# A change to a kernel

A Trainium2 kernel in Tile. Each change is traced through the code before it is run; then its result is given, and at the end why.

## The inputs

From the reference program:

~~~python
D_MODEL = 2048
BATCH = 1
SEQ = 256
DEPTH = 1
N_MIXERS = 3
D_FF = 4 * D_MODEL
D_PLE = 256
NORM_EPS = 1e-6
LN_EPS = 1e-5
NEG = -1e30
NSA_HEADS = 16
NSA_KV_HEADS = 4
NSA_HPG = NSA_HEADS // NSA_KV_HEADS
NSA_HEAD_DIM = D_MODEL // NSA_HEADS
NSA_CMP_LEN = 32
NSA_CMP_STRIDE = 16
NSA_CMP_HIDDEN = NSA_HEAD_DIM
NSA_SEL_LEN = 64
NSA_SEL_TOPK = 16
NSA_SEL_LOCAL = 2
NSA_WINDOW = 512
NSA_Q_BLOCK = 32
NSA_FORCE = 1e9
NSA_IN_WIDTH = NSA_HEADS * NSA_HEAD_DIM + 6 * NSA_KV_HEADS * NSA_HEAD_DIM + 3 * NSA_HEADS
CONV_WIDTH = 31
CONV_INNER = D_MODEL
GLA_HEADS = 4
GLA_DK = D_MODEL // 2 // GLA_HEADS
GLA_DV = D_MODEL // GLA_HEADS
GLA_GATE_RANK = 16
GLA_GATE_NORM = 16.0
GLA_CHUNK = 64
GLA_IN_WIDTH = 2 * GLA_HEADS * GLA_DK + 2 * GLA_HEADS * GLA_DV + GLA_GATE_RANK
N_MIXERS_2 = 4
HEAD_DIM = 64
N_HEADS = D_MODEL // HEAD_DIM
N_KV_HEADS = N_HEADS // 4
GQA_GROUP = N_HEADS // N_KV_HEADS
WINDOW = 128
Q_BLOCK = 128
DIFF_HEADS = D_MODEL // (2 * HEAD_DIM)
def setup_inputs(seed=0):
    out = dict(first_inputs(seed))
    for name, value in second_inputs(seed + 1).items():
        if name != "x":
            out[name + "_2"] = value
    return out
def setup_inputs(seed=0):
    import zlib
    import numpy as np
    out = dict(_drawn_inputs(seed))
    spreads = {}
    factors = {'norm_mix': 6.166,
     'norm_ffn': 9.225,
     'norm_ple': 200.0,
     'nsa_cmp_pos_k': 22.749,
     'nsa_cmp_pos_v': 35.265,
     'swa_sinks_2': 3.333,
     'p': 8.0,
     'ple_w_proj': 8.0,
     'ple_w_gate': 8.0}
    for name, (base, spread) in spreads.items():
        noise = np.random.default_rng([zlib.crc32(name.encode()), seed]).standard_normal(out[name].shape)
        drawn = base * np.exp(spread * noise) if base else spread * noise
        out[name] = __import__('jax').numpy.asarray(drawn.astype(out[name].dtype))
    for name, factor in factors.items():
        out[name] = (out[name] * factor).astype(out[name].dtype)
    return out
~~~

## The kernel

This version passes the check below. Parts that the changes do not touch are left out, as marked.

~~~python
import contextlib
import math
import numpy as np
import concourse.bass as bass
from concourse import mybir
F32 = mybir.dt.float32
F32R = mybir.dt.float32r
AF = mybir.ActivationFunctionType
ALU = mybir.AluOpType
P = 128
S = 256
D = 2048
KD = D // P
NEG = -1e30
EPS = 1e-6
G = 4
CMP_L = 32
CMP_STRIDE = 16
N_CMP = 15
NSA_SCALE = 128 ** -0.5
SWA_HEADS = 32
SWA_SCALE = 0.125
BUCKETS = 32
BANDP = 384
COPIES = 32
NFF1 = 64
NFF2 = 44
QUART = NFF2 // 4
COLS = 512
NG = D // COLS
UNIT = 8
LOOK = 3
W_RAW = 3
W_SPLIT = 4
WARM = 9
ALIGN = 256
SHIFT = 16
V_MIX, V_FFN, V_PLE, V_FIN = 0, 16, 32, 48
V_G2 = 64
V_CONV = 128
V_POSK = V_CONV + 3 * 88
V_POSV = V_POSK + CMP_L
V_SINK = V_POSV + CMP_L
V_W2K = V_SINK + 64
V_W2V = V_W2K + P
NV = V_W2V + P
C_ID, C_ONE = 0, 128
C_MASK = 256
C_CMASK = 512
C_CVALID = 544
C_FOLD = 576
NC_ = 640
def _m_major(w):
    k, m = w.shape
    return w.reshape(k // P, P, m // P, P).transpose(2, 0, 1, 3).reshape(-1, P, P)
def _g_major(w):
    k, m = w.shape
    return w.reshape(k // P, P, m // COLS, COLS // P, P).transpose(2, 0, 3, 1, 4).reshape(-1, P, P)
def _swa_order():
    cols = []
    for t in range(16):
        j, i = divmod(t, 4)
        for h in (8 * j + i, 8 * j + 4 + i):
            cols.extend(range(64 * h, 64 * h + 64))
    return np.asarray(cols)
def _pair_heads():
    return [8 * (u // 2) + 2 * (u % 2) + 4 * h + n for u in range(8) for h in range(2) for n in range(2)]
def _conv_tiles(q):
    return [(i, NFF2 + i) for i in range(q * QUART, (q + 1) * QUART)]
class _Parts(list):
    def __init__(self, held):
        self.held = held
    def add(self, held, *parts):
        for b in parts:
            assert len(b) % UNIT == 0
            self.append(b)
            self.held.extend([held] * (len(b) // UNIT))
def _stream(a):
    held = []
    out = _Parts(held)
    w = a["nsa_w_in"][0]
    kv = {n: w[:, 2048 + 512 * i : 2560 + 512 * i] for i, n in enumerate(("kc", "vc", "ks", "vs", "kw", "vw"))}
    out.add(0, _g_major(kv["vs"]), _g_major(kv["vw"]))
    gates = np.zeros((KD, P, P), np.float32)
    gates[:, :, :48] = w[:, 5120:5168].reshape(KD, P, 48)
    out.add(1, gates)
    tiles = [_m_major(kv[n]).reshape(G, KD, P, P) for n in ("kc", "vc", "ks", "kw")]
    q = _m_major(w[:, :2048]).reshape(4 * G, KD, P, P)
    w1k, w1v = (a[f"nsa_cmp_w1_{n}"][0].reshape(4, CMP_L // 4, P, P) for n in "kv")
    out.add(1, *tiles[0])
    for c in range(4):
# ... lines 92 to 109 left out
    out.add(0, np.concatenate([gate, proj], axis=1).reshape(-1, P, P))
# ... lines 111 to 118 left out
    def ups(pairs):
        return up[:, :, [m for pair in pairs for m in pair]]
# ... lines 121 to 134 left out
def _cols(v):
    return v.reshape(-1, P).T
def _vectors(a):
    out = np.empty((P, NV), np.float32)
    for at, name in ((V_MIX, "norm_mix"), (V_FFN, "norm_ffn"), (V_PLE, "norm_ple")):
# ... lines 140 to 145 left out
    heads = [h for t in range(16) for h in (8 * (t // 4) + t % 4,) * 2 + (8 * (t // 4) + 4 + t % 4,) * 2]
# ... lines 147 to 150 left out
def _rows(a):
    return np.stack([a["norm_final"], a["norm_g_2"][0, 1], a["norm_g_2"][0, 3]])
def _constants():
# ... lines 154 to 156 left out
    c[:, C_FOLD : C_FOLD + 64] = np.tile(np.eye(64), (2, 1))
# ... lines 158 to 172 left out
    band[bucket, np.arange(BANDP)] = 1.0 / SWA_SCALE
    band[:, BANDP:] = np.where(seen, 0.0, NEG)[None, :]
    return c, band
class Weights:
    def __init__(self, nc, pool, src, blocks, held):
        self.nc, self.pool, self.src, self.held = nc, pool, src, held
        self.n, self.units = src.shape[0], -(-blocks // UNIT)
        self.at = self.n_dma = self.n_split = 0
        self.raw, self.both = {}, {}
    def load(self, upto, between=None):
        while self.n_dma < min(upto, self.n):
            c = self.n_dma
            t = self.pool.tile([P, 16 * P], F32, tag="w_raw", name=f"w_raw{c}", bufs=W_RAW)
            half = UNIT * P
            if c < W_RAW:
                for n in range(2):
                    s = slice(n * half, (n + 1) * half)
                    between(2 * c + n)
                    for s in (slice(0, half // 2), slice(half // 2, half)) if c + n == 0 else (s,):
                        self.nc.sync.dma_start(t[:, s], self.src[c][:, s])
            else:
                self.nc.sync.dma_start(t, self.src[c])
            self.raw[c] = t
            self.n_dma += 1
    def split(self, upto):
        nc = self.nc
        while self.n_split < min(upto, self.units):
            u = self.n_split
            self.load(u // 2 + 1)
            raw = self.raw[u // 2][:, (u % 2) * UNIT * P : (u % 2 + 1) * UNIT * P]
            both = self.pool.tile([P, 2 * UNIT * P + ALIGN // 4], F32R, tag="w_split", name=f"w_split{u}",
                                  bufs=W_SPLIT)
            at, step = (SHIFT, UNIT * P + ALIGN // 4) if self.held[u] else (0, UNIT * P)
            hi, lo = both[:, at : at + UNIT * P], both[:, step : step + UNIT * P]
            half = UNIT * P // 2
            for c in (slice(0, half), slice(half, 2 * half)) if u == 0 else (slice(0, 2 * half),):
                nc.scalar.activation(hi[:, c], raw[:, c], AF.Copy)
                nc.vector.tensor_tensor(lo[:, c], raw[:, c], hi[:, c].bitcast(F32), op=ALU.subtract)
            self.both[u] = both, hi, lo
            self.n_split += 1
            if u % 2:
                self.raw.pop(u // 2)
                self.load(u // 2 + 1 + W_RAW)
    def next(self, n):
        u, o = divmod(self.at, UNIT)
        assert o + n <= UNIT
        if o == 0:
            self.split(u + 1 + LOOK)
            self.both.pop(u - 1, None)
        self.at += n
        return u, slice(o * P, (o + n) * P)
    def take(self, n=1):
        u, s = self.next(n)
        _, hi, lo = self.both[u]
        return hi[:, s], lo[:, s]
    def take_both(self):
        u, s = self.next(1)
        assert not self.held[u]
        return self.both[u][0][:, : 2 * UNIT * P].rearrange("p (a n) -> p a n", a=2)[:, :, s]
class Program:
    def __init__(self, tc, ins, out, blocks, held):
        self.tc, self.nc, self.ins, self.out, self.blocks, self.held = tc, tc.nc, ins, out, blocks, held
        self.uid = 0
    def tile(self, pool, shape, dtype, tag, bufs=1):
        self.uid += 1
        return pool.tile(shape, dtype, tag=tag, name=f"{tag}_{self.uid}", bufs=bufs)
    def pad(self, pool, size):
        self.tile(pool, [P, size // 4], F32, f"pad{self.uid}")
    def tmp(self, tag, bufs=2, shape=(P, S), dtype=F32):
        return self.tile(self.base, list(shape), dtype, tag, bufs)
    def ps_mm(self):
        return self.tile(self.psum, [P, 512], F32, "mm", 2)
    def ps_att(self):
        return self.tile(self.psum, [P, 512], F32, "att", 6)
    def slot(self, i, dtype):
        pool = self.base if i < 16 else self.pool_y if i < 24 else self.pool_z
        return self.tile(pool, [P, 512], dtype, f"slot{i}")
    def vec(self, col):
        return self.vecs[:, col : col + 1]
    def mm(self, ps, xs):
        nc, n = self.nc, len(xs)
        for i, x in enumerate(xs):
            hi, lo = self.w.take()
            nc.tensor.matmul(ps, lhsT=hi, rhs=x, start=i == 0, stop=False)
            nc.tensor.matmul(ps[:, S:], lhsT=lo, rhs=x[:, :S], start=False, stop=i == n - 1)
    def mm_beside(self, xs):
        nc, n = self.nc, len(xs)
        tiles = [self.ps_mm(), self.ps_mm(), self.ps_att(), self.ps_att()]
        for k, x in enumerate(xs):
            for ps in tiles:
                hi, lo = self.w.take()
                nc.tensor.matmul(ps, lhsT=hi, rhs=x, start=k == 0, stop=False)
                nc.tensor.matmul(ps[:, S:], lhsT=lo, rhs=x[:, :S], start=False, stop=k == n - 1)
        return tiles
    def mm_rows(self, ps, xs, first=True, last=True):
        nc, n = self.nc, len(xs)
        for i, x in enumerate(xs):
            hi, lo = self.w.take(4)
            for b in range(2):
                xh, xl = x[:, b * P : (b + 1) * P], x[:, S + b * P : S + (b + 1) * P]
                nc.tensor.matmul(ps[b], lhsT=xh, rhs=hi, start=first and i == 0, stop=False)
                nc.tensor.matmul(ps[b], lhsT=xh, rhs=lo, start=False, stop=False)
                nc.tensor.matmul(ps[b], lhsT=xl, rhs=hi, start=False, stop=last and i == n - 1)
    def mm_rows_last(self, ps, xs):
        nc, n = self.nc, W_SPLIT * UNIT // 4
        self.mm_rows(ps, xs[:-n], True, False)
        w = [self.w.take(4) for _ in range(n)]
        for b in range(2):
            for i, (x, (hi, lo)) in enumerate(zip(xs[-n:], w)):
                xh, xl = x[:, b * P : (b + 1) * P], x[:, S + b * P : S + (b + 1) * P]
                nc.tensor.matmul(ps[b], lhsT=xh, rhs=hi, start=False, stop=False)
                nc.tensor.matmul(ps[b], lhsT=xh, rhs=lo, start=False, stop=False)
                nc.tensor.matmul(ps[b], lhsT=xl, rhs=hi, start=False, stop=i == n - 1)
            yield b
    def total(self, ps, out=None):
        nc = self.nc
        t = self.tmp("t", 3)
        nc.scalar.activation(t, ps[:, S : 2 * S], AF.Copy)
        z = self.tmp("z", 3) if out is None else out
        nc.vector.tensor_tensor(z, ps[:, :S], t, op=ALU.add)
        return z
    def split(self, hi, lo, src, gain=None):
        nc = self.nc
        if gain is None:
            nc.scalar.activation(hi, src, AF.Copy)
            nc.vector.tensor_tensor(lo, src, hi.bitcast(F32), op=ALU.subtract)
        else:
            self.last_split = nc.scalar.activation(hi, src, AF.Copy, scale=gain)
            self.last_low = nc.vector.scalar_tensor_tensor(lo, src, gain, hi.bitcast(F32), op0=ALU.mult,
                                                           op1=ALU.subtract)
    def split512(self, dst, src, gain=None):
        self.split(dst[:, :S], dst[:, S : 2 * S], src, gain)
    def add_square(self, acc, src, first):
        nc = self.nc
        if first:
            nc.gpsimd.tensor_tensor(acc, src, src, op=ALU.mult)
        else:
            sq = self.tile(self.x_pool, [P, S], F32, "sq", 2)
            nc.gpsimd.tensor_tensor(sq, src, src, op=ALU.mult)
            nc.gpsimd.tensor_tensor(acc, acc, sq, op=ALU.add)
    def mean_square(self, acc):
        nc = self.nc
        ps = self.ps_att()
        for b in range(2):
            nc.tensor.matmul(ps[:, 2 * b : 2 * b + 2], lhsT=acc[:, b * P : (b + 1) * P],
                             rhs=self.ones[:, :2], start=True, stop=True)
        v = self.tmp("ms", 4, (P, 2))
        nc.vector.tensor_scalar(v, ps[:, 0:4:2], 1.0 / D, EPS, op0=ALU.mult, op1=ALU.add)
        return v
    def row_squares(self, acc, src):
        junk = self.tile(self.base, [P, COLS], F32, "junk")
        self.nc.scalar.activation(junk, src, AF.Square, accum_out=acc)
    def row_mean(self, acc, eps=EPS):
        nc, n = self.nc, acc.shape[1]
        v = self.tmp("sum", 4, (P, n))
        nc.vector.tensor_reduce(v, acc, axis=mybir.AxisListType.X, op=ALU.add)
        m = self.tmp("ms", 4, (P, n))
        if eps is None:
            nc.vector.tensor_scalar(m, v, 1.0 / D, None, op0=ALU.mult)
            return m
        nc.vector.tensor_scalar(m, v, 1.0 / D, eps, op0=ALU.mult, op1=ALU.add)
        return m, v
    def ready_sqrt(self, acc):
        self.nc.scalar.activation(self.tmp("rdy", 1, (P, 1)), acc, AF.Sqrt)
    def rsqrt(self, ve, v=None):
        nc, n = self.nc, ve.shape[1]
        y = self.tmp("rs_y", 2, (P, n))
        if v is None:
            nc.scalar.activation(y, ve, AF.Sqrt)
        else:
            nc.scalar.activation(y, v, AF.Sqrt, scale=1.0 / D, bias=self.eps)
        r = self.tmp("rs_r", 2, (P, n))
        nc.vector.reciprocal(r, y)
        a = self.tmp("rs_a", 2, (P, n))
        nc.vector.tensor_tensor(a, r, r, op=ALU.mult)
        nc.vector.tensor_tensor(a, a, ve, op=ALU.mult)
        nc.vector.tensor_scalar(a, a, -0.5, 1.5, op0=ALU.mult, op1=ALU.add)
        out = self.tmp("rs_o", 4, (P, n))
        nc.vector.tensor_tensor(out, r, a, op=ALU.mult)
        return out
    def columns(self, rows, g, at, gain, alone=False):
        nc = self.nc
        out = []
        n = 1 if alone else 2
        for k0 in range(0, 4, n):
            ps = self.ps_att() if alone else self.ps_mm()
            for kk in range(n):
                for b in range(2):
                    c = kk * S + b * P
                    nc.tensor.transpose(ps[:, c : c + P], rows[b][:, (k0 + kk) * P : (k0 + kk + 1) * P], self.ident)
            for kk in range(n):
                k = 4 * g + k0 + kk
                x = self.slot(at + k, F32R)
                self.split512(x, ps[:, kk * S : (kk + 1) * S], self.vec(gain + k))
                out.append(x)
        return out
    def spread(self, col, tag):
        nc = self.nc
        diag = self.tmp("diag", 1, (P, 2, P))
        for b in range(2):
            nc.vector.tensor_scalar(diag[:, b], self.ident, col[:, b : b + 1], None, op0=ALU.mult)
        ps = self.ps_att()
        nc.tensor.matmul(ps[:, :S], lhsT=self.ones, rhs=diag.rearrange("p b t -> p (b t)"), start=True, stop=True)
        out = self.tmp(tag, 1)
        nc.scalar.activation(out, ps[:, :S], AF.Copy)
        return out
    def build(self):
        tc, nc, ins = self.tc, self.nc, self.ins
        self.base = tc.alloc_tile_pool(name="base", bufs=1)
        self.psum = tc.alloc_tile_pool(name="psum", bufs=1, space=bass.MemoryType.PSUM)
        self.dram = tc.alloc_tile_pool(name="dram", bufs=1, space=bass.MemoryType.DRAM)
        self.pad(self.base, 64)
        self.w = Weights(nc, self.base, ins["w"], self.blocks, self.held)
        self.vecs = self.tile(self.base, [P, NV], F32, "vecs")
        cst = self.tile(self.base, [P, NC_], F32, "cst")
        self.ident = cst[:, C_ID : C_ID + P]
# ... lines 389 to 393 left out
        self.eps = self.tile(self.base, [P, 1], F32, "eps")
        nc.vector.memset(self.eps, EPS)
        nc.scalar.dma_start(self.vecs[:, :KD], ins["vec"][:, :KD])
        self.x_pool = x_pool = tc.alloc_tile_pool(name="x0", bufs=1, side="right")
        x0 = [self.tile(x_pool, [P, 2, S], F32, f"x{i}") for i in range(KD // 2)]
        def load_x(i):
            nc.sync.dma_start(x0[i], ins["x"][:, 2 * i : 2 * i + 2])
        self.w.load(W_RAW, load_x)
        for i in range(2 * W_RAW, KD // 2):
            load_x(i)
        nc.scalar.dma_start(cst, ins["cst"])
        nc.scalar.dma_start(self.vecs[:, KD:], ins["vec"][:, KD:])
        idle = self.tile(x_pool, [P, COLS], F32R, "idle")
        nc.vector.memset(idle.bitcast(F32), 0.0)
        ps = self.ps_mm()
        for i in range(WARM):
            nc.tensor.matmul(ps, lhsT=idle[:, :P], rhs=idle, start=True, stop=True)
        xs = []
        acc = self.tile(x_pool, [P, S], F32, "acc")
        self.ps_vs = [self.ps_att(), self.ps_att()]
        for k in range(KD):
            src = x0[k // 2][:, k % 2]
            if k % 2 == 0:
                self.w.split(k // 2 + 1)
            x = self.slot(k, F32R)
            self.split512(x, src, self.vec(V_MIX + k))
            self.add_square(acc, src, k == 0)
            xs.append(x)
            self.mm_rows(self.ps_vs, [x], k == 0, k == KD - 1)
        self.pad(self.base, 96)
        self.nsa(xs, acc)
        self.ffn()
# ... lines 426 to 428 left out
        for pool in (self.pool_z, self.pool_y, self.dram, self.psum, self.base):
            pool.release()
        assert self.w.at == self.blocks
    def band_bias(self):
        nc, ins = self.nc, self.ins
        pool = self.tc.alloc_tile_pool(name="band", bufs=1)
        table = self.tile(pool, [BUCKETS, SWA_HEADS], F32, "table")
        hot = self.tile(pool, [BUCKETS, 2 * BANDP], F32, "hot")
        nc.sync.dma_start(table, ins["table"])
        nc.sync.dma_start(hot, ins["band"])
        ps = self.ps_att()
        nc.tensor.matmul(ps[:SWA_HEADS, :BANDP], lhsT=table, rhs=hot[:, :BANDP], start=True, stop=True)
        rows = self.tile(pool, [SWA_HEADS, BANDP], F32, "rows")
        nc.vector.tensor_tensor(rows, ps[:SWA_HEADS, :BANDP], hot[:, BANDP:], op=ALU.add)
        self.band = self.tile(self.dram, [SWA_HEADS, COPIES, BANDP], F32, "bandd")
        for c in range(0, COPIES, 16):
            nc.sync.dma_start(self.band[:, c : c + 16], rows[:, None, :].to_broadcast([SWA_HEADS, 16, BANDP]))
        pool.release()
    def nsa(self, xs, acc):
        tc, nc = self.tc, self.nc
        kv_pool = pool = tc.alloc_tile_pool(name="nsa", bufs=1)
        vhi, vlo, ps_v = {}, {}, {}
        for name in ("s", "w"):
            vhi[name] = self.tile(pool, [P, 2, 512], F32R, f"vhi_{name}")
            vlo[name] = self.tile(pool, [P, 2, 512], F32R, f"vlo_{name}")
            if name == "s":
                ps_v[name] = self.ps_vs
            else:
                ps_v[name] = [self.ps_att(), self.ps_att()]
                self.mm_rows(ps_v[name], xs)
        rc = self.rsqrt(self.mean_square(acc))
        rb = self.spread(rc, "rb")
        self.x_pool.release()
        for name in ("s", "w"):
            for b in range(2):
                self.split(vhi[name][:, b], vlo[name][:, b], ps_v[name][b], rc[:, b : b + 1])
        ps = self.ps_mm()
        self.mm(ps, xs)
        z = self.total(ps)
        ps = self.ps_att()
        for b in range(2):
            nc.tensor.transpose(ps[:, b * P : b * P + 48], z[:48, b * P : (b + 1) * P], self.ident[:48, :48])
        gates = self.tile(pool, [P, 2, 16, 3], F32, "gates")
# ... lines 472 to 475 left out
        def project(out):
            ps = self.ps_mm()
            self.mm(ps, xs)
            z = self.total(ps)
            if out is None:
                out = self.tile(kv_pool, [P, S], F32, "pz", 2)
            nc.gpsimd.tensor_tensor(out, z, rb, op=ALU.mult)
            return out
        kh, kl, qs, qf = {}, {}, {}, {}
        def key(g, r):
            if r == 0:
                kh[g] = self.tile(kv_pool, [P, 2, 2, P], F32R, "kh", 2)
                kl[g] = self.tile(kv_pool, [P, 2, 2, P], F32R, "kl", 2)
            z = project(None).rearrange("p (b t) -> p b t", b=2)
            self.split(kh[g][:, :, r], kl[g][:, :, r], z)
        def query(h):
            qs[h] = self.tile(kv_pool, [P, 512], F32R, "q", 4)
            qf[h] = self.tile(kv_pool, [P, S], F32, "qf", 4)
            self.split512(qs[h], project(qf[h]))
        cpool = tc.alloc_tile_pool(name="cmp", bufs=1, side="right")
        kc = self.tile(pool, [P, G, 16], F32, "kc")
        vc = self.tile(pool, [48, G, P], F32R, "vc")
        raw = {}
        for name in ("k", "v"):
            raw[name] = self.tile(cpool, [P, G, S], F32, f"raw_{name}")
        for g in range(G):
            project(raw["k"][:, g])
        ck = self.compress(cpool, "k", raw["k"], V_POSK, kc, vc)
        for g in range(G):
            project(raw["v"][:, g])
            next(ck)
        cv = self.compress(cpool, "v", raw["v"], V_POSV, kc, vc)
        for f, i in ((lambda r: key(0, r), 0), (lambda r: key(0, r), 1), (query, 0), (query, 1)):
            f(i)
            next(cv)
        self.pad(cpool, ALIGN - 32)
        cpool.release()
        o_pool = tc.alloc_tile_pool(name="nsa_o", bufs=1, side="right")
        o = [self.tile(o_pool, [P, 2, 512], F32R, f"o{i}") for i in range(8)]
        self.pad(o_pool, ALIGN - 32)
        pool = tc.alloc_tile_pool(name="att", bufs=1)
        pc = self.tile(pool, [P, 4, 48], F32R, "pc")
        sm, pt = {}, {}
        def scores(i):
            g = i // 2
            k_h, k_l = kh[g].rearrange("p b r t -> p (b r t)"), kl[g].rearrange("p b r t -> p (b r t)")
            ps0, ps1 = self.ps_att(), [self.ps_att(), self.ps_att()]
            for h in range(2):
                q = qs[2 * i + h]
                for b in range(2):
                    dst = ps0[:, h * S : (h + 1) * S] if b == 0 else ps1[h]
                    n = S if b == 0 else 512
                    qh, ql = q[:, b * P : (b + 1) * P], q[:, S + b * P : S + (b + 1) * P]
                    nc.tensor.matmul(dst, lhsT=qh, rhs=k_h[:, :n], start=True, stop=False)
                    nc.tensor.matmul(dst, lhsT=qh, rhs=k_l[:, :n], start=False, stop=False)
                    nc.tensor.matmul(dst, lhsT=ql, rhs=k_h[:, :n], start=False, stop=True)
            psc = self.ps_att()
            for b in range(2):
                for h in range(2):
                    dst = psc[:, 16 * (2 * b + h) : 16 * (2 * b + h) + 16]
                    nc.tensor.matmul(dst, lhsT=qf[2 * i + h][:, b * P : (b + 1) * P], rhs=kc[:, g],
                                     start=True, stop=True)
            for h in range(2):
                qs.pop(2 * i + h), qf.pop(2 * i + h)
            p0 = self.tile(pool, [P, 2, 2, P], F32, "p0")
            p1 = [self.tile(pool, [P, 2, 2, P], F32, f"p1{h}") for h in range(2)]
# ... lines 542 to 581 left out
        def flip(i):
            p0, p1 = sm.pop(i)
            banks = []
            for r in range(2):
                t = self.ps_att()
                for h in range(2):
                    nc.tensor.transpose(t[:, h * S : h * S + P], p0[:, h, r], self.ident)
                    nc.tensor.transpose(t[:, h * S + P : (h + 1) * S], p1[h][:, 0, r], self.ident)
                banks.append((t, P, 512))
            t = self.ps_att()
            for r in range(2):
                for h in range(2):
                    at = r * S + h * P
                    nc.tensor.transpose(t[:, at : at + P], p1[h][:, 1, r], self.ident)
            banks.append((t, P, 512))
            t = self.ps_att()
            for h in range(2):
                for b in range(2):
                    at = h * S + b * P
                    nc.tensor.transpose(t[:48, at : at + P], pc[:, 2 * b + h].bitcast(F32), self.ident)
            ct = self.tile(pool, [48, 512], F32R, "pth3")
            nc.scalar.activation(ct, t[:48], AF.Copy)
            out = []
            for n, (t, rows, cols) in enumerate(banks):
                hi = self.tile(pool, [rows, cols], F32R, f"pth{n}")
                lo = self.tile(pool, [rows, cols], F32R, f"ptl{n}")
                self.split(hi, lo, t[:rows, :cols])
                out.append((hi, lo))
            pt[i] = out + [ct]
# ... lines 611 to 617 left out
            def add(dst, vh, vl, ph, pl):
                nonlocal first
                nc.tensor.matmul(dst, lhsT=vh, rhs=ph, start=first, stop=False)
                nc.tensor.matmul(dst, lhsT=vh, rhs=pl, start=False, stop=False)
                nc.tensor.matmul(dst, lhsT=vl, rhs=ph, start=False, stop=False)
                first = False
# ... lines 624 to 633 left out
        step = 0
        def after():
            nonlocal step
            for f, i in todo.pop(step, []):
                f(i)
            step += 1
        for g in range(G):
# ... lines 641 to 644 left out
            for h in range(4 * g, 4 * g + 4):
                if h > 1:
                    query(h)
                if h % 2:
                    todo.setdefault(step + 1, []).append((scores, h // 2))
                    todo.setdefault(step + 3, []).insert(0, (flip, h // 2))
                    todo.setdefault(step + 4, []).append((values, h // 2))
                after()
        heads = [o[h // 2][:, h % 2] for h in range(16)]
        ps = [self.ps_mm(), self.ps_mm()]
        for h in range(0, 12, 3):
            self.mm_rows(ps, heads[h : h + 3], h == 0, False)
            after()
        assert not todo
        pool.release()
        kv_pool.release()
        self.pool_y = tc.alloc_tile_pool(name="slots_y", bufs=1)
        self.hres = [[self.slot(16 + NG * b + g, F32) for g in range(NG)] for b in range(2)]
        for g in range(NG):
            for b in range(2):
                nc.sync.dma_start(self.hres[b][g], self.ins["xn"][:, b, g * COLS : (g + 1) * COLS])
        self.acc = self.tmp("racc", 2, (P, 2, NG))
        self.xs = []
        for g in range(NG):
            if g == 0:
                self.mm_rows(ps, heads[12:], False, True)
            else:
                ps = [self.ps_att(), self.ps_att()]
                self.mm_rows(ps, heads)
            for b in range(2):
                h = self.hres[b][g]
# ... lines 676 to 679 left out
    def compress(self, pool, name, raw, pos, kc, vc):
        nc = self.nc
        ps = self.ps_att()
        for c in range(4):
            blk = self.tile(pool, [P, 8, G, 16], F32, "blk", 2)
            nc.gpsimd.memset(blk[:, :, :, N_CMP:], 0.0)
            for g in range(G):
                src = bass.AP(tensor=raw.tensor, offset=raw[:, g, 8 * c : 8 * c + 1].offset,
                              ap=[list(raw.ap[0]), [1, 8], [CMP_STRIDE, N_CMP]])
                nc.gpsimd.tensor_tensor(
                    blk[:, :, g, :N_CMP], src,
                    self.vecs[:, pos + 8 * c : pos + 8 * c + 8, None].to_broadcast([P, 8, N_CMP]), op=ALU.add)
            parts = self.tile(pool, [P, 8, 2, 64], F32R, "blkr", 2)
            self.split(parts[:, :, 0], parts[:, :, 1], blk.rearrange("p l g n -> p l (g n)"))
            for l in range(8):
                nc.tensor.matmul(ps[:, : 2 * P], lhsT=parts[:, l].rearrange("p a n -> p (a n)"),
                                 rhs=self.w.take_both(), start=c + l == 0, stop=c == 3 and l == 7)
            if c < 3:
                yield
        t = self.tile(pool, [P, P], F32, "cz")
        nc.scalar.activation(t, ps[:, P : 2 * P], AF.Copy)
        nc.vector.tensor_tensor(t, ps[:, :P], t, op=ALU.add)
        ps = self.ps_att()
        nc.tensor.matmul(ps[:, :64], lhsT=t, rhs=self.fold, start=True, stop=True)
        h = self.tile(pool, [P, G, 16], F32, f"ch_{name}")
        nc.scalar.activation(h.rearrange("p g n -> p (g n)"), ps[:, :64], AF.Silu)
        ps = self.ps_att()
        if name == "k":
            nc.tensor.matmul(ps[:, :64], lhsT=self.vecs[:, V_W2K : V_W2K + P], rhs=h.rearrange("p g n -> p (g n)"),
                             start=True, stop=True)
            nc.scalar.activation(kc.rearrange("p g n -> p (g n)"), ps[:, :64], AF.Copy)
        else:
            h3 = self.tile(pool, [P, G, 3, 16], F32, "ch3")
            nc.vector.tensor_copy(h3, h[:, :, None, :].to_broadcast([P, G, 3, 16]))
            for g in range(G):
                nc.tensor.matmul(ps[:48, g * P : (g + 1) * P], lhsT=h3[:, g].rearrange("p a n -> p (a n)"),
# ... lines 716 to 721 left out
    def ffn(self):
        tc, nc, xs, hres = self.tc, self.nc, self.xs, self.hres
        pool = tc.alloc_tile_pool(name="ffn", bufs=1)
        r2 = self.tmp("r2", 1, (P, 2))
        nc.vector.reciprocal(r2, self.row_mean(self.acc)[0])
        self.acc = self.tmp("racc", 2, (P, 2, NG))
        self.xs = []
        half = NFF1 // 2
        for part in range(2):
            hs = []
            beside = self.mm_beside(xs) if part == 0 else []
            for m in range(half):
                if m < len(beside):
                    ps = beside[m]
                else:
                    ps = self.ps_mm()
                    self.mm(ps, xs)
                z = self.total(ps)
                h = self.tile(pool, [P, S], F32, "hz", 2)
                nc.vector.scalar_tensor_tensor(h, z, 0.0, z, op0=ALU.max, op1=ALU.mult)
                hr = self.tile(pool, [P, 512], F32R, f"h{m}")
                self.split512(hr, h)
                hs.append(hr)
            if part == 0:
                self.band_bias()
            for g in range(NG):
                ps = [self.ps_att(), self.ps_att()]
                self.mm_rows(ps, hs)
                for b in range(2):
                    h = hres[b][g]
                    nc.vector.scalar_tensor_tensor(h, ps[b], r2[:, b : b + 1], h, op0=ALU.mult, op1=ALU.add)
                    if part == 1:
                        self.row_squares(self.acc[:, b, g : g + 1], h)
                if part == 1:
                    self.xs += self.columns([hres[b][g] for b in range(2)], g, 0, V_PLE)
        pool.release()
    def ple(self):
        tc, nc, xs, hres = self.tc, self.nc, self.xs, self.hres
        self.pool_z = tc.alloc_tile_pool(name="slots_z", bufs=1)
        pool = tc.alloc_tile_pool(name="ple", bufs=1)
        pin = self.tile(pool, [P, 2, S], F32, "pin")
        nc.sync.dma_start(pin, self.ins["p"])
        gain = self.tile(pool, [P, D], F32, "gain")
        nc.sync.dma_start(gain, self.ins["rows"][0:1].to_broadcast([P, D]))
        pr = [self.tile(pool, [P, 512], F32R, f"pr{k}") for k in range(2)]
# ... lines 767 to 769 left out
        self.acc = self.tmp("racc", 2, (P, 2, NG))
        self.acc2 = self.tmp("racc2", 1, (P, 2, NG))
        self.xs = []
        for g in range(NG):
# ... lines 774 to 777 left out
            for b in range(2):
                h = hres[b][g]
                sg = self.tile(pool, [P, COLS], F32, "sg", 2)
# ... lines 781 to 788 left out
    def swa(self):
        tc, nc, xs, hres = self.tc, self.nc, self.xs, self.hres
        pool = tc.alloc_tile_pool(name="swa", bufs=1)
        nsink = self.tile(pool, [P, 64], F32, "nsink")
        nc.scalar.activation(nsink, self.vecs[:, V_SINK : V_SINK + 64], AF.Copy, scale=-1.0)
        vh = self.tile(pool, [P, 2, 4, 192], F32R, "vh")
        vl = self.tile(pool, [P, 2, 4, 192], F32R, "vl")
        for t in (vh, vl):
            nc.gpsimd.memset(t[:, :, :, 64:128].bitcast(F32), 0.0)
        ps_v = [self.ps_att(), self.ps_att()]
# ... lines 799 to 805 left out
        nc.vector.tensor_tensor(rc, r4, self.rsqrt(v5), op=ALU.mult)
        rb = self.spread(rc, "rb")
        kt = [self.tile(pool, [P, 512], F32R, f"kt{j}") for j in range(4)]
# ... lines 809 to 820 left out
        def scores(t):
            j = t // 4
            if t % 2 == 0:
                both = self.tile(pool, [P, 2, 2, S], F32, "bias", 2)
                size = COPIES * BANDP
                for n in range(0, P, COPIES):
                    src = bass.AP(tensor=self.band.tensor, offset=self.band.offset + 2 * t * size + P - 1 - n,
                                  ap=[[BANDP - 1, COPIES], [size, 4], [1, S]])
                    nc.sync.dma_start(both[n : n + COPIES].rearrange("p h t k -> p (h t) k"), src)
                biases[t // 2] = both
            bias = biases[t // 2][:, :, t % 2]
            q = qs.pop(t)
            p = self.tile(pool, [P, 2, 384], F32, "p", 2)
            top = self.tmp("top", 2, (P, 4))
            den = self.tmp("den", 2, (P, 4))
            parts = []
            for h in range(2):
                ps = self.ps_att()
                rows = slice(64 * h, 64 * h + 64)
                for b in range(2):
                    n = P * (b + 1)
                    dst = ps[:, b * P : b * P + n]
                    qh, ql = q[rows, b * P : (b + 1) * P], q[rows, S + b * P : S + (b + 1) * P]
                    k_h, k_l = kt[j][rows, :n], kt[j][rows, S : S + n]
                    nc.tensor.matmul(dst, lhsT=qh, rhs=k_h, start=True, stop=False)
                    nc.tensor.matmul(dst, lhsT=qh, rhs=k_l, start=False, stop=False)
                    nc.tensor.matmul(dst, lhsT=ql, rhs=k_h, start=False, stop=True)
                    parts.append((2 * h + b, dst, p[:, h, b * P : b * P + n], bias[:, h, S - n :]))
            for c, src, dst, bs in parts:
                nc.vector.tensor_tensor_reduce(dst, src, bs, -SWA_SCALE, nsink[:, 4 * t + c : 4 * t + c + 1],
                                               ALU.add, ALU.min, accum_out=top[:, c : c + 1])
                nc.scalar.activation(dst, dst, AF.Exp, bias=top[:, c : c + 1], scale=-1.0,
                                     accum_out=den[:, c : c + 1])
            e = self.tmp("es", 2, (P, 4))
            nc.vector.tensor_tensor(e, top, nsink[:, 4 * t : 4 * t + 4], op=ALU.subtract)
            nc.scalar.activation(e, e, AF.Exp)
            nc.vector.tensor_tensor(den, den, e, op=ALU.add)
            f = self.tmp("f", 2, (P, 4))
            nc.vector.reciprocal(f, den)
            for c, _, dst, _ in parts:
                nc.gpsimd.tensor_scalar(dst, dst, f[:, c : c + 1], 1.0, op0=ALU.mult, op1=ALU.mult)
            sm[t] = p
        def flip(t):
            p = sm.pop(t)
            if t % 2 == 0:
                pt[t // 2] = [[self.tile(pool, [P, 2, 2, n], F32R, f"pt{x}{n}") for x in "hl"] for n in (S, P)]
            t0, t1 = self.ps_att(), self.ps_att()
            for h in range(2):
                nc.tensor.transpose(t0[:, h * S : h * S + P], p[:, h, 0:P], self.ident)
                nc.tensor.transpose(t0[:, h * S + P : (h + 1) * S], p[:, h, P : 2 * P], self.ident)
                nc.tensor.transpose(t1[:, h * P : (h + 1) * P], p[:, h, 2 * P :], self.ident)
            for ps, n, (hi, lo) in zip((t0, t1), (S, P), pt[t // 2]):
                self.split(hi[:, :, t % 2], lo[:, :, t % 2], ps[:, : 2 * n].rearrange("p (h q) -> p h q", h=2))
# ... lines 874 to 891 left out
        step = 0
        def after():
            nonlocal step
            order = (values, flip, scores)
            for f, i in sorted(todo.pop(step, []), key=lambda e: order.index(e[0])):
                f(i)
            step += 1
        for t in range(16):
# ... lines 900 to 903 left out
            qs[t] = self.tile(pool, [P, 512], F32R, "q", 3)
# ... lines 905 to 913 left out
        heads = [o[t] for t in range(12)]
        ps = [self.ps_mm(), self.ps_mm()]
# ... lines 916 to 919 left out
        heads = [o[t] for t in range(16)]
        pool.release()
        gain = []
        for g in range(NG):
            gain.append(self.slot(32 + g, F32))
            nc.sync.dma_start(gain[g], self.ins["rows"][1:2, g * COLS : (g + 1) * COLS].to_broadcast([P, COLS]))
        acc = self.tmp("racc", 2, (P, 2, NG))
        ms = [[self.slot(24 + NG * b + g, F32) for g in range(NG)] for b in range(2)]
        def evict(g, b, ps):
            self.row_squares(acc[:, b, g : g + 1], ps[b])
            nc.vector.tensor_tensor(ms[b][g], ps[b], gain[g], op=ALU.mult)
        for g in range(NG):
            if g == 0:
                self.mm_rows(ps, heads[12:], False, True)
            else:
                ps = [self.ps_att(), self.ps_att()]
                self.mm_rows(ps, heads)
            for b in range(2):
                evict(g, b, ps)
            if g == NG - 2:
                self.ready_sqrt(acc[:, 0, g : g + 1])
        r6 = self.rsqrt(*self.row_mean(acc))
        self.acc = self.tmp("racc", 2, (P, 2, NG))
        self.xs = []
        lows = []
        for g in range(NG):
            with tc.issue_after(lows[g - 2].ins) if g > 1 else contextlib.nullcontext():
                for b in range(2):
                    h = hres[b][g]
                    step = nc.vector.scalar_tensor_tensor(h, ms[b][g], r6[:, b : b + 1], h, op0=ALU.mult, op1=ALU.add)
            self.xs += self.columns([hres[b][g] for b in range(2)], g, 0, V_G2 + 32, alone=True)
            lows.append(self.last_low)
            if g == 0:
                self.first_step = step
    def conv_ffn(self):
        tc, nc, xs, hres = self.tc, self.nc, self.xs, self.hres
        pool = tc.alloc_tile_pool(name="conv", bufs=1)
        hs = {}
        gain = self.tile(pool, [P, D], F32, "gain")
        nc.sync.dma_start(gain, self.ins["rows"][2:3].to_broadcast([P, D]))
        us = [self.tile(pool, [P, S + 2], F32, f"u{i}") for i in range(4)]
        self.pad(pool, ALIGN // 2)
# ... lines 962 to 964 left out
        def conv(ps, f):
            nonlocal count
            u = us[count % len(us)]
            count += 1
            nc.gpsimd.tensor_tensor(u[:, 2:], self.total(ps), rb, op=ALU.mult)
            c = self.tile(pool, [P, S], F32, "c", 4)
            w = [self.vec(V_CONV + 88 * j + f) for j in range(3)]
            nc.scalar.activation(c, u[:, 2:], AF.Copy, scale=w[2])
            nc.vector.scalar_tensor_tensor(c, u[:, 1 : S + 1], w[1], c, op0=ALU.mult, op1=ALU.add)
            nc.vector.scalar_tensor_tensor(c, u[:, :S], w[0], c, op0=ALU.mult, op1=ALU.add)
            return c
        def hidden(i, ps_g, ps_v):
            cg, cv = conv(ps_g, i), conv(ps_v, NFF2 + i)
            sg = self.tile(pool, [P, S], F32, "sg", 2)
            nc.scalar.activation(sg, cg, AF.Silu)
            h = self.tile(pool, [P, S], F32, "hz", 2)
            nc.vector.tensor_tensor(h, sg, cv, op=ALU.mult)
            hs[i] = self.tile(pool, [P, 512], F32R, "h", QUART + 3)
            self.split512(hs[i], h)
        def up(pairs):
            for g, _ in pairs:
                ps = [self.ps_mm(), self.ps_mm()]
                for s in ps:
                    self.mm(s, xs)
                hidden(g, *ps)
        ys = [[self.slot(32 + NG * b + g, F32) for g in range(NG)] for b in range(2)]
        acc = self.tmp("racc", 2, (P, 2, NG))
        def evict(q, g, b, ps):
            y = ys[b][g]
            if q == 0:
                nc.scalar.activation(y, ps[b], AF.Copy)
                return
            nc.vector.tensor_tensor(y, ps[b], y, op=ALU.add)
            if q == 3:
                self.row_squares(acc[:, b, g : g + 1], y)
                eng = nc.gpsimd if g == NG - 1 else nc.vector
                eng.tensor_tensor(y, y, gain[:, g * COLS : (g + 1) * COLS], op=ALU.mult)
# ... lines 1002 to 1014 left out
        def finish(b):
            r7 = self.rsqrt(*self.row_mean(acc[:, b : b + 1]))
            for g in range(NG):
                y = ys[b][g]
                if b == 0 and g in (1, 2):
                    nc.scalar.activation(y, y, AF.Copy, scale=r7)
                    nc.gpsimd.tensor_tensor(y, y, hres[b][g], op=ALU.add)
                else:
                    nc.vector.scalar_tensor_tensor(y, y, r7, hres[b][g], op0=ALU.mult, op1=ALU.add)
                nc.sync.dma_start(self.out[:, b, g * COLS : (g + 1) * COLS], y)
# ... lines 1025 to 1032 left out
        for n, (i, _) in enumerate(first[:2]):
# ... lines 1034 to 1041 left out
def kernel(**inputs):
# ... lines 1043 to 1047 left out
    w, blocks, held = _stream(a)
# ... lines 1049 to 1060 left out
    ins = {
        k: nc.dram_tensor(f"in_{k}", v.shape, mybir.dt.from_np(v.dtype), kind="ExternalInput").ap()
        for k, v in arrays.items()
    }
    out = nc.dram_tensor("out_0", (P, 2, D), F32, kind="ExternalOutput").ap()
# ... lines 1066 to 1072 left out
~~~

## The check

Each version is built for the chip and then run in the instruction-level simulator with its race detector on. The run must end, and the outputs must be finite and agree with the reference within bounds. A version can fail by a data race, a semaphore race, a deadlock, NaN or inf, wrong values, a read of memory that it has not written, or a refusal by the build. The simulator fills memory that was never written with NaN and refuses most reads of bytes that still belong to an earlier tile. Tile gives a tile its slot at its first write; tiles of one tag take their slots in the order in which the code first writes them, while other ready work may be reordered; a deadlock over slots is found when the kernel is built.

## Change 1, to the kernel above

~~~diff
--- before.py
+++ after.py
@@ -80,7 +80,8 @@
     out = _Parts(held)
     w = a["nsa_w_in"][0]
     kv = {n: w[:, 2048 + 512 * i : 2560 + 512 * i] for i, n in enumerate(("kc", "vc", "ks", "vs", "kw", "vw"))}
-    out.add(0, _g_major(kv["vs"]), _g_major(kv["vw"]))
+    both = [_g_major(kv[n]).reshape(KD, 4, P, P) for n in ("vs", "vw")]
+    out.add(0, np.concatenate(both, axis=1).reshape(-1, P, P))
     gates = np.zeros((KD, P, P), np.float32)
     gates[:, :, :48] = w[:, 5120:5168].reshape(KD, P, 48)
     out.add(1, gates)
@@ -180,17 +181,22 @@
         self.at = self.n_dma = self.n_split = 0
         self.raw, self.both = {}, {}
     def load(self, upto, between=None):
+        if between:
+            self.between = between
         while self.n_dma < min(upto, self.n):
             c = self.n_dma
             t = self.pool.tile([P, 16 * P], F32, tag="w_raw", name=f"w_raw{c}", bufs=W_RAW)
             half = UNIT * P
             if c < W_RAW:
                 for n in range(2):
+                    self.between(2 * c + n)
                     s = slice(n * half, (n + 1) * half)
-                    between(2 * c + n)
                     for s in (slice(0, half // 2), slice(half // 2, half)) if c + n == 0 else (s,):
                         self.nc.sync.dma_start(t[:, s], self.src[c][:, s])
             else:
+                if 2 * c < KD:
+                    for n in range(2):
+                        self.between(2 * c + n)
                 self.nc.sync.dma_start(t, self.src[c])
             self.raw[c] = t
             self.n_dma += 1
@@ -397,10 +403,8 @@
         self.x_pool = x_pool = tc.alloc_tile_pool(name="x0", bufs=1, side="right")
         x0 = [self.tile(x_pool, [P, 2, S], F32, f"x{i}") for i in range(KD // 2)]
         def load_x(i):
-            nc.sync.dma_start(x0[i], ins["x"][:, 2 * i : 2 * i + 2])
+            nc.sync.dma_start(x0[i // 2][:, i % 2], ins["x"][:, i])
         self.w.load(W_RAW, load_x)
-        for i in range(2 * W_RAW, KD // 2):
-            load_x(i)
         nc.scalar.dma_start(cst, ins["cst"])
         nc.scalar.dma_start(self.vecs[:, KD:], ins["vec"][:, KD:])
         idle = self.tile(x_pool, [P, COLS], F32R, "idle")
@@ -410,16 +414,16 @@
             nc.tensor.matmul(ps, lhsT=idle[:, :P], rhs=idle, start=True, stop=True)
         xs = []
         acc = self.tile(x_pool, [P, S], F32, "acc")
-        self.ps_vs = [self.ps_att(), self.ps_att()]
+        self.ps_v = [[self.ps_att(), self.ps_att()] for _ in range(2)]
         for k in range(KD):
             src = x0[k // 2][:, k % 2]
-            if k % 2 == 0:
-                self.w.split(k // 2 + 1)
+            self.w.split(k + 1)
             x = self.slot(k, F32R)
             self.split512(x, src, self.vec(V_MIX + k))
             self.add_square(acc, src, k == 0)
             xs.append(x)
-            self.mm_rows(self.ps_vs, [x], k == 0, k == KD - 1)
+            for ps in self.ps_v:
+                self.mm_rows(ps, [x], k == 0, k == KD - 1)
         self.pad(self.base, 96)
         self.nsa(xs, acc)
         self.ffn()
@@ -447,15 +451,11 @@
     def nsa(self, xs, acc):
         tc, nc = self.tc, self.nc
         kv_pool = pool = tc.alloc_tile_pool(name="nsa", bufs=1)
-        vhi, vlo, ps_v = {}, {}, {}
+        vhi, vlo = {}, {}
+        ps_v = dict(zip(("s", "w"), self.ps_v))
         for name in ("s", "w"):
             vhi[name] = self.tile(pool, [P, 2, 512], F32R, f"vhi_{name}")
             vlo[name] = self.tile(pool, [P, 2, 512], F32R, f"vlo_{name}")
-            if name == "s":
-                ps_v[name] = self.ps_vs
-            else:
-                ps_v[name] = [self.ps_att(), self.ps_att()]
-                self.mm_rows(ps_v[name], xs)
         rc = self.rsqrt(self.mean_square(acc))
         rb = self.spread(rc, "rb")
         self.x_pool.release()
@@ -508,6 +508,9 @@
         for f, i in ((lambda r: key(0, r), 0), (lambda r: key(0, r), 1), (query, 0), (query, 1)):
             f(i)
             next(cv)
+            next(ck, None)
+        for _ in cv:
+            pass
         self.pad(cpool, ALIGN - 32)
         cpool.release()
         o_pool = tc.alloc_tile_pool(name="nsa_o", bufs=1, side="right")
@@ -516,6 +519,7 @@
         pool = tc.alloc_tile_pool(name="att", bufs=1)
         pc = self.tile(pool, [P, 4, 48], F32R, "pc")
         sm, pt = {}, {}
+        side = self.ps_mm
         def scores(i):
             g = i // 2
             k_h, k_l = kh[g].rearrange("p b r t -> p (b r t)"), kl[g].rearrange("p b r t -> p (b r t)")
@@ -529,7 +533,7 @@
                     nc.tensor.matmul(dst, lhsT=qh, rhs=k_h[:, :n], start=True, stop=False)
                     nc.tensor.matmul(dst, lhsT=qh, rhs=k_l[:, :n], start=False, stop=False)
                     nc.tensor.matmul(dst, lhsT=ql, rhs=k_h[:, :n], start=False, stop=True)
-            psc = self.ps_att()
+            psc = side()
             for b in range(2):
                 for h in range(2):
                     dst = psc[:, 16 * (2 * b + h) : 16 * (2 * b + h) + 16]
@@ -594,7 +598,7 @@
                     at = r * S + h * P
                     nc.tensor.transpose(t[:, at : at + P], p1[h][:, 1, r], self.ident)
             banks.append((t, P, 512))
-            t = self.ps_att()
+            t = side()
             for h in range(2):
                 for b in range(2):
                     at = h * S + b * P
@@ -651,6 +655,7 @@
                     todo.setdefault(step + 4, []).append((values, h // 2))
                 after()
         heads = [o[h // 2][:, h % 2] for h in range(16)]
+        side = self.ps_att
         ps = [self.ps_mm(), self.ps_mm()]
         for h in range(0, 12, 3):
             self.mm_rows(ps, heads[h : h + 3], h == 0, False)
@@ -662,7 +667,8 @@
         self.hres = [[self.slot(16 + NG * b + g, F32) for g in range(NG)] for b in range(2)]
         for g in range(NG):
             for b in range(2):
-                nc.sync.dma_start(self.hres[b][g], self.ins["xn"][:, b, g * COLS : (g + 1) * COLS])
+                eng = nc.sync if g else nc.scalar
+                eng.dma_start(self.hres[b][g], self.ins["xn"][:, b, g * COLS : (g + 1) * COLS])
         self.acc = self.tmp("racc", 2, (P, 2, NG))
         self.xs = []
         for g in range(NG):
@@ -694,8 +700,7 @@
             for l in range(8):
                 nc.tensor.matmul(ps[:, : 2 * P], lhsT=parts[:, l].rearrange("p a n -> p (a n)"),
                                  rhs=self.w.take_both(), start=c + l == 0, stop=c == 3 and l == 7)
-            if c < 3:
-                yield
+            yield
         t = self.tile(pool, [P, P], F32, "cz")
         nc.scalar.activation(t, ps[:, P : 2 * P], AF.Copy)
         nc.vector.tensor_tensor(t, ps[:, :P], t, op=ALU.add)
@@ -703,6 +708,7 @@
         nc.tensor.matmul(ps[:, :64], lhsT=t, rhs=self.fold, start=True, stop=True)
         h = self.tile(pool, [P, G, 16], F32, f"ch_{name}")
         nc.scalar.activation(h.rearrange("p g n -> p (g n)"), ps[:, :64], AF.Silu)
+        yield
         ps = self.ps_att()
         if name == "k":
             nc.tensor.matmul(ps[:, :64], lhsT=self.vecs[:, V_W2K : V_W2K + P], rhs=h.rearrange("p g n -> p (g n)"),
@@ -858,7 +864,10 @@
             f = self.tmp("f", 2, (P, 4))
             nc.vector.reciprocal(f, den)
             for c, _, dst, _ in parts:
-                nc.gpsimd.tensor_scalar(dst, dst, f[:, c : c + 1], 1.0, op0=ALU.mult, op1=ALU.mult)
+                if c < 2:
+                    nc.scalar.activation(dst, dst, AF.Copy, scale=f[:, c : c + 1])
+                else:
+                    nc.gpsimd.tensor_scalar(dst, dst, f[:, c : c + 1], 1.0, op0=ALU.mult, op1=ALU.mult)
             sm[t] = p
         def flip(t):
             p = sm.pop(t)
@@ -928,7 +937,7 @@
         def evict(g, b, ps):
             self.row_squares(acc[:, b, g : g + 1], ps[b])
             nc.vector.tensor_tensor(ms[b][g], ps[b], gain[g], op=ALU.mult)
-        for g in range(NG):
+        for g in range(NG - 1):
             if g == 0:
                 self.mm_rows(ps, heads[12:], False, True)
             else:
@@ -938,19 +947,45 @@
                 evict(g, b, ps)
             if g == NG - 2:
                 self.ready_sqrt(acc[:, 0, g : g + 1])
-        r6 = self.rsqrt(*self.row_mean(acc))
+        def factor(b):
+            return self.rsqrt(*self.row_mean(acc[:, b : b + 1]))
+        def step(b, g):
+            h = hres[b][g]
+            return nc.vector.scalar_tensor_tensor(h, ms[b][g], r6[b], h, op0=ALU.mult, op1=ALU.add)
+        def turn(k, b):
+            nc.tensor.transpose(early[k // 2][:, k % 2 * S + b * P : k % 2 * S + (b + 1) * P],
+                                hres[b][k // 4][:, k % 4 * P : (k % 4 + 1) * P], self.ident)
+        ps = [self.ps_att(), self.ps_att()]
+        halves = self.mm_rows_last(ps, heads)
+        next(halves)
+        evict(NG - 1, 0, ps)
+        r6 = [factor(0)]
+        for g in range(NG):
+            step(0, g)
+        next(halves)
+        early = [self.ps_att() for _ in range(4)]
+        for k in range(8):
+            turn(k, 0)
+        evict(NG - 1, 1, ps)
+        r6.append(factor(1))
+        assert next(halves, None) is None
         self.acc = self.tmp("racc", 2, (P, 2, NG))
         self.xs = []
         lows = []
         for g in range(NG):
             with tc.issue_after(lows[g - 2].ins) if g > 1 else contextlib.nullcontext():
-                for b in range(2):
-                    h = hres[b][g]
-                    step = nc.vector.scalar_tensor_tensor(h, ms[b][g], r6[:, b : b + 1], h, op0=ALU.mult, op1=ALU.add)
-            self.xs += self.columns([hres[b][g] for b in range(2)], g, 0, V_G2 + 32, alone=True)
+                last = step(1, g)
+            if g < 2:
+                for k in range(4 * g, 4 * g + 4):
+                    turn(k, 1)
+                    x = self.slot(k, F32R)
+                    self.split512(x, early[k // 2][:, k % 2 * S : (k % 2 + 1) * S], self.vec(V_G2 + 32 + k))
+                    self.xs.append(x)
+            else:
+                self.xs += self.columns([hres[b][g] for b in range(2)], g, 0, V_G2 + 32, alone=True)
             lows.append(self.last_low)
             if g == 0:
-                self.first_step = step
+                self.first_step = last
     def conv_ffn(self):
         tc, nc, xs, hres = self.tc, self.nc, self.xs, self.hres
         pool = tc.alloc_tile_pool(name="conv", bufs=1)
~~~

### Trace

1. Hunks in diff order.
 - `_stream`: vs and vw blocks are interleaved per k.
 - `Weights.load`: stores `self.between`, and calls it for c < 8.
 - `load_x`: one [P, S] half of an `x0` tile per DMA; the trailing loop is gone.
 - `build`: `self.ps_v` holds four `att` banks, `split(k + 1)` replaces `split(k // 2 + 1)`, and there are two `mm_rows` per k.
 - `nsa`: the second V pass is removed; `next(ck, None)` and a drain of `cv` are added.
 - `side`: moves two PSUM tiles from `att` to `mm`, then back to `att`.
 - `hres` g=0 DMAs move to the scalar queue.
 - `compress`: one more yield after c=3 and one after Silu.
 - `swa`: two of four scalings move to ScalarE; the last output group uses `mm_rows_last`, a factor per half, and early transposes into four `att` banks.

2. Stream order. `_g_major` of a 2048x512 matrix gives 64 blocks ordered k, then four columns. Reshaped to (16, 4, P, P) and joined on axis 1, unit k is vs(k) x4, vw(k) x4. The loop `for ps in self.ps_v: self.mm_rows(ps, [x], ...)` takes 4 then 4, first "s", then "w" after `dict(zip(("s", "w"), self.ps_v))`. There are still 128 blocks and 16 units with held 0, so `take` stays aligned and later units do not move.

3. Is every `x` half loaded before it is read? `load(3, load_x)` issues halves 0..5. Splitting odd u calls `load(u // 2 + 4)`: u=1 gives c=3 with halves 6, 7; u=3 gives c=4 with 8, 9; u=9 gives c=7 with 14, 15. At iteration k the take of unit k runs `split(k + 4)`, so u=1 and u=3 are split in iteration 0 and u=9 in iteration 6. Half 14 is read in iteration 14. At c=8, `2 * c < KD` is 16 < 16, false. All 16 halves are written once, before their readers, into `x0[i // 2][:, i % 2]`, which is the view `src` reads.

4. Can the sync queue lock? It holds x6, x7, w3, x8, x9, w4, and so on. w3 waits for raw 0, freed by splits 0 and 1, which need only w0. w4 waits on splits 2 and 3, needing w1 and no x. w5 waits on splits 4 and 5, which reuse the slots of units 0 and 1, freed by matmuls on x0 and x1. w7 waits on splits 8 and 9, freed by iterations 4 and 5, with x4 and x5 loaded at the start. Each wait points at something queued earlier.

5. `split(k + 1)`: at k=0 it splits unit 0; later it is a no-op because the previous take reached unit k+2. In iteration k units k..k+3 are live, four tiles for `W_SPLIT = 4`.

6. PSUM in the first phase. Four `att` tiles accumulate, `start` only at k=0, each in its own bank, so no start flag clears another group; the Trainium skill's PSUM page confines the clear to the written bank. `mean_square` takes the fifth tile and `spread` the sixth. The gates' transposes need a seventh, and get it once the `tensor_scalar` in `mean_square` has read the fifth tile; that read comes before `rc` and needs no V bank. No cycle.

7. Generators. The passing code calls `next(ck)` four times against three printed yields, so a further yield must lie in the left-out end of `compress`. Now the first four nexts cover c=0..3, each with its eight `take_both`, so the weight order is the same as before. In the second loop `next(ck, None)` first does `cz`, fold and Silu, then writes `kc`, then returns None or the end. `cv` runs c=0..3 there and `for _ in cv` finishes `vc`. Both end before `cpool.release()`, and `kc`, `vc` precede any `scores`. Tag `cz` has one buffer: ck's copy is read in its own step, before cv's is written. The accumulating `ps` of cv stays in its own bank while ck takes others.

8. Does `side` starve `mm`? A `project` tile is read by `total` at once. `psc` is consumed in `scores` (the reading lines are left out), and flip's `t[:48]` is read by `nc.scalar.activation(ct, t[:48], AF.Copy)` in the same call. So every `mm` tile's printed last reader precedes the first write two tiles later. In the tail, `ps = [self.ps_mm(), self.ps_mm()]` holds both slots over the four `after()` calls, where flip(6), scores(7) and flip(7) run. `side = self.ps_att` is set before those calls and the closures read the cell, so they go to `att`, as in the passing version.

9. `hres` loads for g=0 on the scalar queue: that queue may issue plain DMAs, and the destinations are whole slots. The wait for the released pools depends on earlier traced work, so it points backwards.

10. SWA scaling: `parts` holds c=0..3; c<2 go to ScalarE as `AF.Copy` with a [P, 1] scale, the form `Program.split` already uses. Source and destination are the same SBUF slice, elementwise. `f` is written before by `reciprocal`. All four slices are still scaled.

11. `mm_rows_last` in mid-stream is the sharper question. n = 8, so `mm_rows` covers heads 0..7 with `last=False`, then eight `take(4)` cover units u..u+3. Those takes also run `split(u + 4)` up to `split(u + 7)`, so units u+4, u+5, u+6 are written in the code before the matmuls that read u, u+1, u+2. Four slots are held by u..u+3. Does split u+4 wait on something that waits on it? It needs unit u's last matmul, in b=1. The b=1 matmuls need units u..u+3, whose splits do not wait on u+4 (u+3 takes the slot of u-1, whose matmuls are traced earlier), plus `ps[1]`, already open. Between b=0 and b=1 no PE instruction depends on ScalarE or VectorE. So even if those engines stood at split u+4 in order, PE would run through b=1 and free the slot; evict and factor follow. Units u+5 and u+6 go the same way. The cycle does not exist.

12. Factor and step. `acc[:, b : b + 1]` is [P, 1, 4]; `row_mean` reduces to [P, 1], the shape `finish` already uses. evict(3, 0) writes the last acc column of half 0 before `factor(0)`; evicts g=0..2 came from the shortened loop, and `ready_sqrt` still fires at g=2. `def step` rebinds the counter that `after` uses, but no `after()` is called in the printed lines beyond it. `r6[b]` exists when each step runs.

13. Early banks. `ps` (2) plus `early` (4) is six `att`. turn(k, 0) for k=0..7 reads hres[0][0..1] after step(0, g); turn(k, 1) follows step(1, g). Columns k%2*256 + b*128 tile each bank exactly, and `split512` reads only after both halves are written. Does turn(k+1, 1) collide with the read of k in one bank? Tile serializes same-bank accesses of two engines within a tensor, and these `nc.tensor.transpose` calls accumulate nothing. For g=2, 3 `columns` needs one bank per k; `ps` is freed by evict(3, 1) and `early` by its splits, all traced earlier.

14. Slots 0..15 are rewritten after the b=1 matmuls in the code, and `lows[g - 2]` is set by `last_low` in both branches. `assert next(halves, None) is None` holds after two yields. The uses of `first_step` are left out; it is still the b=1, g=0 step.

15. Weighing. No step reached a fault. The riskiest new access is the overwriting of the slots of u..u+2 by splits traced before their readers. It is closed by the b=1 loop in `mm_rows_last`, which depends on none of those splits, while the slot wait keeps the bytes intact. The forecast is a pass, with leftover doubt about the left-out parts of `scores`, `values` and `conv_ffn`.

Verdict before the run: it passes the check (chance of passing: 85 in 100).

### Result

The version passed the check. It also gave the right result on a Trainium2 chip.

## Why change 1 passed

A near version deadlocked:

~~~text
DeadlockException: Deadlock detected!
Tile mm_418_3159 (needed by I-3160, InstMatmult from kernel.py::604) is waiting for a slot of tag 'mm' of pool 'psum' (bufs=2); all of that tag's slots are held by mm_413_3116, mm_414_3117.
Tile w_split100_3417 (needed by I-3418, InstActivation from kernel.py::215) is waiting for a slot of tag 'w_split' of pool 'base' (bufs=4); all of that tag's slots are held by w_split96_3281, w_split97_3296, w_split98_3347, w_split99_3400.
Tile w_raw53_3465 (needed by I-3466, InstDMACopy from kernel.py::200) is waiting for a slot of tag 'w_raw' of pool 'base' (bufs=3); all of that tag's slots are held by w_raw50_3251, w_raw51_3299, w_raw52_3403.
[cut]
~~~

From that version to this one:

~~~diff
--- before.py
+++ after.py
@@ -520,4 +520,5 @@
         pc = self.tile(pool, [P, 4, 48], F32R, "pc")
         sm, pt = {}, {}
+        side = self.ps_mm
         def scores(i):
             g = i // 2
@@ -533,5 +534,5 @@
                     nc.tensor.matmul(dst, lhsT=qh, rhs=k_l[:, :n], start=False, stop=False)
                     nc.tensor.matmul(dst, lhsT=ql, rhs=k_h[:, :n], start=False, stop=True)
-            psc = self.ps_mm()
+            psc = side()
             for b in range(2):
                 for h in range(2):
@@ -598,5 +599,5 @@
                     nc.tensor.transpose(t[:, at : at + P], p1[h][:, 1, r], self.ident)
             banks.append((t, P, 512))
-            t = self.ps_mm()
+            t = side()
             for h in range(2):
                 for b in range(2):
@@ -655,4 +656,5 @@
                 after()
         heads = [o[h // 2][:, h % 2] for h in range(16)]
+        side = self.ps_att
         ps = [self.ps_mm(), self.ps_mm()]
         for h in range(0, 12, 3):
~~~

The tail is where this most easily breaks. `ps = [self.ps_mm(), self.ps_mm()]` takes both slots of tag `mm`, and the sums stay open until `self.mm_rows(ps, heads[12:], False, True)`. Between them the four `after()` calls run the last four steps, with `flip(6)`, `scores(7)` and `flip(7)`, whose results become `heads[12:]`. An `mm` request there waits for slots that only close after it.

`side = self.ps_att`, set before `ps`, prevents this: the closures read `side` when called, so `psc` and the `t[:48]` tile go to the six `att` banks.

The near version wrote `self.ps_mm()` at both places. Its message has `mm_418_3159` waiting while `mm_413_3116` and `mm_414_3117` hold both slots. Numbering fits: 413 and 414 are likely `ps`; the first of those steps starts with `flip(6)`, whose three `att` tiles would be 415 to 417, and 418 its `t`. The `w_split` and `w_raw` waits are likely knock-on.

The rule, from the code and the message, is that `bufs=2` gives a third `mm` tile no slot until an earlier one's last access. During the earlier loop `side` stays `ps_mm`; there `total` reads each `project` tile at once. Before the change both tiles used `ps_att()` throughout.

The trace in hindsight. The forecast was right. Step 8 decided it: it found both `mm` slots held over the four tail `after()` calls, named the three calls, and closed with `side = self.ps_att`. On recount, no printed line overturns a step's conclusion. Which calls run in the tail does not depend on the left-out lines of the loop over `g`. Step 15 ranked the weight slots of `mm_rows_last` as the riskiest access; step 11's closing of them agrees with the pass. Step 7's inference about a further yield, the readers of `psc` in step 8, and step 14's link between slots 0..15 and the b=1 matmuls rest on left-out lines. The simulator pass and the right result on the chip settle those doubts for this build.

To carry over. When a temporary PSUM tile moves to another tag, check every call site of its closure, including deferred calls in a tail where long-lived accumulators hold all of that tag's slots and wait on that closure's result.
